# A change to a kernel

A Trainium2 kernel in raw Bass. Each change is traced through the code before it is run; then its result is given, and at the end why.

## The inputs

From the reference program:

~~~python
D_MODEL = 1024
BATCH = 1
SEQ = 256
DEPTH = 2
N_MIXERS = 2
N_HEADS = 16
HEAD_DIM = D_MODEL // N_HEADS
MOBA_BLOCK = 256
MOBA_TOPK = 3
Q_CHUNK = 32
ROPE_THETA = 10000.0
CONV_WIDTH = 3
D_FF = 2816
RMS_EPS = 1e-6
NEG_INF = -1e30
N_CONV_LAYERS = (DEPTH + 1) // 2
N_ATTN_LAYERS = DEPTH // 2
DEPTH_2 = 1
HEAD_DIM_2 = 64
Q_BLOCK = 128
EPS = 1e-6
NEG = -1e30
FORCE_SCORE = 1e4
SB_HEADS = 8
SB_W = SB_HEADS * HEAD_DIM_2
NSA_HEADS = 8
NSA_GROUPS = 2
NSA_HPG = NSA_HEADS // NSA_GROUPS
NSA_W = NSA_HEADS * HEAD_DIM_2
NSA_KV_W = NSA_GROUPS * HEAD_DIM_2
CMP_LEN = 32
CMP_STRIDE = 16
SEL_BLOCK = 64
SEL_TOPN = 4
WINDOW = 256
HGRN_HEADS = 4
HGRN_DK = 128
HGRN_DV = 128
HGRN_K_W = HGRN_HEADS * HGRN_DK
HGRN_V_W = HGRN_HEADS * HGRN_DV
HGRN_CHUNK = 64
N_BRANCH = 3
IN_SPLITS = (SB_W, SB_W, SB_W, NSA_W, 6 * NSA_KV_W, 3 * NSA_HEADS, HGRN_K_W, HGRN_K_W, HGRN_V_W, HGRN_V_W, N_BRANCH * D_MODEL)
IN_WIDTH = sum(IN_SPLITS)
PEER_HEADS = 8
PEER_NKEYS = 128
PEER_TOPK = 16
def setup_inputs(seed=0):
    out = dict(first_inputs(seed))
    for name, value in second_inputs(seed + 1).items():
        if name != "x":
            out[name + "_2"] = value
    return out
def setup_inputs(seed=0):
    import zlib
    import numpy as np
    out = dict(_drawn_inputs(seed))
    spreads = {}
    factors = {'ffn_norm': 3.174,
     'norm_mix_2': 6.92,
     'norm_ffn_2': 64.0,
     'nsa_cmp_pe_2': 31.928,
     'hgrn_norm_2': 24.224,
     'norm_final_2': 8.1}
    for name, (base, spread) in spreads.items():
        noise = np.random.default_rng([zlib.crc32(name.encode()), seed]).standard_normal(out[name].shape)
        drawn = base * np.exp(spread * noise) if base else spread * noise
        out[name] = jnp.asarray(drawn.astype(out[name].dtype))
    for name, factor in factors.items():
        out[name] = (out[name] * factor).astype(out[name].dtype)
    return out
~~~

## The kernel

This version passes the check below. Parts that the changes do not touch are left out, as marked.

~~~python
import numpy as np
import concourse.bass as bass
from concourse import mybir
F32 = mybir.dt.float32
F32R = mybir.dt.float32r
U32 = mybir.dt.uint32
ALU = mybir.AluOpType
ACT = mybir.ActivationFunctionType
AX = mybir.AxisListType
P = 128
T = 256
D = 1024
KD = D // P
FF = 2816
NF = FF // P
HD = 64
# ... lines 17 to 19 left out
RING = 3
LEVELS = [1 << l for l in range(8)]
NKEY = 128
TOPK = 16
# ... lines 24 to 43 left out
class Step:
    def __init__(self, s, stride=0, i=None):
        self.s, self.stride, self.i = s, stride, i
    def lin(self, a, b=0):
        v = a * self.s + b
        return v if self.i is None else self.i * (a * self.stride) + v
    def mod(self, n, a=1, b=0):
        assert self.i is None or (a * self.stride) % n == 0
        return (a * self.s + b) % n
    def div(self, n, a=1, b=0):
        assert self.i is None or (a * self.stride) % n == 0
        v = (a * self.s + b) // n
        return v if self.i is None else self.i * (a * self.stride // n) + v
class Chain:
    def __init__(self, eng, sem):
        self.eng, self.sem, self.n, self.per, self.i = eng, sem, 0, 0, None
    def mark(self, ins):
        ins.then_inc(self.sem, 1)
        self.n += 1
        return self.n
    def need(self, k=None):
        k = self.n if k is None else k
        self.eng.wait_ge(self.sem, k if self.i is None else self.i * self.per + k)
# ... lines 67 to 69 left out
def steps(eng, chain, lo, hi, body, fn, first=0, per=0):
    n = lo
    while n < min(first, hi):
        fn(Step(n))
        n += 1
    turns = (hi - n) // body
    if turns > 1:
        with eng.Fori(0, turns) as i:
            if chain is not None:
                at = chain.n
                chain.i, chain.per = i, per * body
            for u in range(body):
                fn(Step(n + u, body, i))
            if chain is not None:
                assert chain.n - at == per * body, (chain.n - at, per, body)
                chain.n = at + per * body * turns
                chain.i = None
        n += body * turns
    while n < hi:
        fn(Step(n))
        n += 1
def chunk_plan():
    at, out = 0, {}
    for name, n in [("sc", 4 * KD), ("ffn0", 3 * NF), ("qkv", 24), ("wo", KD), ("ffn1", 3 * NF),
                    ("p_split", 16), ("p_tok", 6), ("p_feat", 16), ("merge", 6 * KD),
                    ("pq", KD), ("peer", 2 * NKEY)]:
        out[name] = at
        at += n
# ... lines 98 to 103 stand in the diff
    def sb(name, shape, dt=F32):
        return nc.alloc_sbuf_tensor(name, shape, dt)
    base = (nc.sbuf_base + 63) // 64 * 64
    END = (nc.sbuf_usable_end - base) // 32 * 8
    names = {}
    def at(o, *dims, parts=P, dt=F32):
        n = int(np.prod(dims))
        assert o >= 0 and o + n <= END, (o, n, END)
        name = f"m{o}_{len(names)}"
        names[name] = 1
        v = nc.alloc_sbuf_tensor_at(name, [parts, n], dt, offset=base + 4 * o)[:, :]
        if len(dims) == 2:
            v = v.rearrange("p (a b) -> p a b", a=dims[0])
        elif len(dims) == 3:
            v = v.rearrange("p (a b c) -> p a b c", a=dims[0], b=dims[1])
        elif len(dims) == 4:
            v = v.rearrange("p (a b c d) -> p a b c d", a=dims[0], b=dims[1], c=dims[2])
        return v
    class Area:
        def __init__(self, at_, end=END):
            self.at, self.end = at_, end
        def take(self, *dims, parts=P, dt=F32):
            o = self.at
            self.at += (int(np.prod(dims)) + 7) // 8 * 8
            assert self.at <= self.end, (self.at, self.end)
            return at(o, *dims, parts=parts, dt=dt)
    l_ = Area(0)
    raw = l_.take(RING, D)
    w_hi, w_lo = l_.take(RING, D, dt=F32R), l_.take(RING, D, dt=F32R)
    x = l_.take(KD, T)
    h_hi, h_lo = l_.take(KD, T, dt=F32R), l_.take(KD, T, dt=F32R)
# ... lines 135 to 140 stand in the diff
    A0 = l_.at
    def con_(name, n=None):
        o = COFF[name]
        return cons[:, o:o + (n or dict(CPARTS)[name])]
    def par_(name, a, n=1):
        return tabs[:, bass.ds(a + POFF[name], n)]
    ident = con_("ident")
    ps = nc.alloc_psum_tensor("ps", [P, 8, 512], F32)
    acc = ps[:, 0:4, :]
    f_ = Area(END - 8 * T)
    conv_g, conv_u, copied, rope_a, rope_b = f_.take(T), f_.take(T), f_.take(2, T), f_.take(T), f_.take(T)
    silu_o, z_f = f_.take(T), f_.take(T)
    sg = at(END - 6 * T, 3, T)
    m_ = Area(A0)
# ... lines 155 to 157 left out
    O_ATT = m_.at
# ... lines 159 to 164 left out
    O_OT = m_.at
    oT_hi, oT_lo = m_.take(12, T, dt=F32R), m_.take(12, T, dt=F32R)
    O_HF = m_.at
    hfeat = m_.take(16, T)
    gates = m_.take(2, 24)
    wg_s = m_.take(KD, 24)
    SCR = m_.at
    sq, h_f = at(O_HF, KD, T), at(O_HF + KD * T, KD, T)
    c_ = Area(O_OT, O_HF)
# ... lines 174 to 177 left out
    ceT = at(O_ATT, 16, P, parts=CMP)
    s_ = Area(SCR)
# ... lines 180 to 182 left out
    g_ = Area(SCR)
    h_tmp, h_lf, h_k, h_lb = (g_.take(4, T) for _ in range(4))
    h_o = h_lb
    g2_ = Area(A0, O_ATT - 2 * D)
    lv_q, lv_k = g2_.take(2, 4 * P), g2_.take(2, 4 * P)
# ... lines 188 to 197 stand in the diff
    t_g = t_.take(16, TOPK)
# ... lines 199 to 211 stand in the diff
    s_cmp = sem("compression_loaded")
    s_keys = sem("sub_keys_loaded")
    keys_zeroed = sem("sub_keys_zeroed")
    ring_full = [sem(f"ring_full{r}") for r in range(RING)]
    chunk_done = sem("chunk_multiplied")
# ... lines 217 to 227 left out
    lo_done = [sem(f"chunk_lo_ready{r}") for r in range(RING)]
    z_full = sem("z_full_ready")
# ... lines 230 to 234 left out
    z_ready = sem("z_ready")
# ... lines 236 to 255 left out
    lv_widened, lv_exp, r_zeroed = sem("level_sums_widened"), sem("level_decays_ready"), sem("sums_behind_zeroed")
    lv_ready, lv_scored = sem("level_operands_ready"), sem("level_scores_ready")
    lv_values, lv_masked, lv_turned = sem("level_values_gathered"), sem("level_scores_masked"), sem("level_values_transposed")
# ... lines 259 to 266 stand in the diff
    HB = {"moba": 0, "sb": 16, "nsa0w": 24, "nsa0s": 28, "nsa1w": 32, "nsa1s": 36, "end": 40}
    MB = {b: b - 8 * (b > HB["sb"]) for b in HB.values()}
    TC = {"qkv": 0, "p_split": 24, "p_tok": 40, "p_feat": 46, "pq": 62}
    def bank(par, sub):
        return ps[:, 4 + 2 * par + sub // 2, (sub % 2) * T:(sub % 2) * T + T]
    def stream_all(sp):
        def one(st):
            r = st.mod(RING)
            if st.s >= RING:
                sp.wait_ge(lo_done[r], st.div(RING))
            sp.dma_start(raw[:, r, :], stream[st.lin(1), :, :]).then_inc(ring_full[r], 16)
        steps(sp, None, 0, NCH, RING, one, first=RING)
    def split_hi(act, st, a, b):
        if st.i is None and a * st.s + b >= NCH:
            return
        r = st.mod(RING, a, b)
        v = 16 * ((a * st.s + b) // RING + 1)
        act.wait_ge(ring_full[r], v if st.i is None else st.i * (16 * (a * st.stride // RING)) + v)
        nc.scalar.activation(w_hi[:, r, :], raw[:, r, :], ACT.Copy).then_inc(hi_done, 1)
    def split_lo(eng, ops, st, a, b):
        if st.i is None and a * st.s + b >= NCH:
            return
        r = st.mod(RING, a, b)
        eng.wait_ge(hi_done, st.lin(a, b + 1))
        ops.tensor_tensor(w_lo[:, r, :], raw[:, r, :], w_hi[:, r, :].bitcast(F32), ALU.subtract)\
            .then_inc(lo_done[r], 1)
    def walk_act(act, st, a, b):
        act.wait_ge(chunk_done, st.lin(a, b + 1))
        split_hi(act, st, a, b + RING)
    def walk_dve(dve, st, a, b):
        if st.mod(RING, a, b) < 2:
            split_lo(dve, nc.vector, st, a, b + RING)
    def range_act(act, lo, hi):
        steps(act, None, lo, hi, RING, lambda st: walk_act(act, st, 1, 0), first=lo + 1)
    def range_dve(dve, lo, hi):
        steps(dve, None, lo, hi, RING, lambda st: walk_dve(dve, st, 1, 0))
# ... lines 303 to 305 left out
    def arrived(pe, st, a, b):
        r = st.mod(RING, a, b)
        v = (a * st.s + b) // RING + 1
        pe.wait_ge(lo_done[r], v if st.i is None else st.i * (a * st.stride // RING) + v)
        return r
# ... lines 311 to 316 left out
    def up(pe, slot, out, k0=0, nk=KD, rhs=(h_hi, h_lo), r0=0, inc=True, hwait=None):
        for k in range(nk):
            if hwait is not None and k % 2 == 0:
                pe.wait_ge(h_part, hwait + k // 2 + 1)
            ins = exact(out, wt(slot, k0 + k), (rhs[0][:, r0 + k, :], rhs[1][:, r0 + k, :]), k == 0, k == nk - 1)
        if inc:
            ins.then_inc(chunk_done, 1)
    def down(pe, slot, src, first, final):
        for o in range(KD):
            ins = exact(acc[:, o // 2, (o % 2) * T:(o % 2) * T + T], wt(slot, o), src, first and o % 2 == 0,
                        final, skip_group_check=True)
        ins.then_inc(chunk_done, 1)
    def up_at(name, per, j, u):
        return per, CH[name] + u - (1 if j > 0 else 0)
    def down_at(name, per, n, j):
        return per, CH[name] + (per - 2 if j < n else -1)
# ... lines 333 to 338 left out
    def gated_pe(pe, name, n, ups, body, free, free_base, hb):
        def one(st):
            if st.s < n:
                if st.s >= 2:
                    pe.wait_ge(free, st.lin(1, free_base - 1))
                for u in range(ups):
                    up(pe, arrived(pe, st, *up_at(name, ups + 1, st.s, u)), bank(st.mod(2), u),
                       hwait=hb if st.s == 0 and u == 0 else None)
            if st.s >= 1:
                pe.wait_ge(z_ready, st.lin(1, ZB[name]))
                r = arrived(pe, st, *down_at(name, ups + 1, n, st.s))
                down(pe, r, (z_hi, z_lo), st.s == 1, st.s == n)
        steps(pe, None, 0, n, body, one, first=2)
        one(Step(n))
# ... lines 353 to 356 left out
    def norm_act(act, n, source, base, hb=None):
        for k in range(4):
            act.wait_ge(source, base + (k + 1 if source is x_part else 0))
# ... lines 360 to 367 left out
    def norm_dve(dve, dc, n, weight, hb=None):
# ... lines 369 to 375 left out
        for k in range(KD):
            ins = nc.vector.scalar_tensor_tensor(dst[:, k, :], x[:, k, :], par_(weight, k), rstd[:, :],
# ... lines 378 to 384 left out
        for k in range(4):
            dve.wait_ge(hi_part, hb + k + 1)
            nc.vector.tensor_tensor(h_lo[:, 2 * k:2 * k + 2, :], h_f[:, 2 * k:2 * k + 2, :],
                                    h_hi[:, 2 * k:2 * k + 2, :].bitcast(F32), ALU.subtract).then_inc(h_part, 1)
        dve.wait_ge(h_part, hb + 4)
    def split_z(dve, dc, st, name, per, n):
        dve.wait_ge(z_full, st.lin(1, ZB[name] + 1))
        if st.s >= 1:
            a, b = down_at(name, per, n, st.s)
            dve.wait_ge(chunk_done, st.lin(a, b + 1))
        dc.link(nc.vector.tensor_copy(z_hi, z_f))
        nc.vector.tensor_tensor(z_lo, z_f, z_hi.bitcast(F32), ALU.subtract).then_inc(z_ready, 1)
        if st.s >= 1:
            walk_dve(dve, st, a, b)
    def last_down_dve(dve, name, per, n):
        dve.wait_ge(chunk_done, CH[name] + per * n)
# ... lines 401 to 407 left out
    def ffn_dve(dve, dc, name, wname, sems0):
        n = NF
        def one(st):
# ... lines 411 to 413 left out
            dve.wait_ge(chunk_done, st.lin(a, b + 1))
            if st.s >= 1:
                dve.wait_ge(z_ready, st.lin(1, ZB[name]))
# ... lines 417 to 430 left out
            nc.vector.tensor_tensor(z_f, silu_o, conv_u, ALU.mult).then_inc(z_full, 1)
            split_z(dve, dc, st, name, 3, n)
        steps(dve, dc, 0, n, 2, one, first=2, per=5)
        last_down_dve(dve, name, 3, n)
    def ffn_act(act, name, sems0):
        def one(st):
            for u in range(2):
                walk_act(act, st, *up_at(name, 3, st.s, u))
            act.wait_ge(conv_g_done, st.lin(1, sems0 + 1))
            nc.scalar.activation(silu_o, conv_g, ACT.Silu).then_inc(silu_done, 1)
            if st.s >= 1:
                walk_act(act, st, *down_at(name, 3, NF, st.s))
        steps(act, None, 0, NF, 2, one, first=2)
        walk_act(act, Step(NF), *down_at(name, 3, NF, NF))
    def sc_dve(dve, dc):
        def one(st):
# ... lines 447 to 450 left out
            dve.wait_ge(chunk_done, st.lin(a, b + 1))
            dve.wait_ge(c_copied, st.lin(1, 1))
            if st.s >= 1:
                dve.wait_ge(z_ready, st.lin(1))
# ... lines 455 to 457 left out
            nc.vector.tensor_tensor(z_f, conv_g, bank(par, 0), ALU.mult).then_inc(z_full, 1)
# ... lines 459 to 461 left out
    def sc_act(act):
        def one(st):
            for u in range(2):
                walk_act(act, st, *up_at("sc", 4, st.s, u))
            if st.s >= 1:
                act.wait_ge(z_ready, st.lin(1))
            nc.scalar.activation(silu_o, bank(st.mod(2), 1), ACT.Copy).then_inc(c_copied, 1)
            walk_act(act, st, *up_at("sc", 4, st.s, 2))
            if st.s >= 1:
                walk_act(act, st, *down_at("sc", 4, KD, st.s))
        steps(act, None, 0, KD, 6, one)
        walk_act(act, Step(KD), *down_at("sc", 4, KD, KD))
    def project_pe(pe, name, n, tokens_out=False, skip=0, hb=None):
        def one(st):
# ... lines 476 to 480 left out
            if not tokens_out:
                up(pe, r, bank(par, 0), hwait=hb if st.s == 0 else None)
# ... lines 483 to 487 left out
            ins.then_inc(chunk_done, 1)
        steps(pe, None, skip, skip + n, 6, one, first=1 if hb is not None else 0)
    def copy_heads(act, ac, st, g, dst):
        src = bank(st.mod(2, 1, g), 0)
        nc.scalar.activation(dst[:, st.lin(2), :], src[0:HD, :], ACT.Copy)
        return nc.scalar.activation(dst[:, st.lin(2, 1), :], src[HD:P, :], ACT.Copy)
    def copy_tokens(act, ac, st, g, dst, skip):
        src = bank(st.mod(2, 1, g), 0).rearrange("p (c f) -> p c f", c=2)
# ... lines 496 to 498 left out
    def project_act(act, ac, name, n, copy, *args, skip=0):
        def one(st):
            act.wait_ge(chunk_done, st.lin(1, CH[name] + 1))
            copy(act, ac, st, TC[name], *args).then_inc(tile_copied, 1)
            split_hi(act, st, 1, CH[name] + RING)
        steps(act, None, skip, skip + n, 6, one)
    def qk_pe(pe):
# ... lines 506 to 511 left out
        def one(st):
            if st.s >= 2:
                pe.wait_ge(tile_copied, st.lin(1, -1))
            up(pe, arrived(pe, st, 1, CH["qkv"]), bank(st.mod(2), 0), hwait=8 if st.s == 0 else None)
            if st.s >= 1:
                swap(st)
        steps(pe, None, 0, 16, 6, one, first=4)
        swap(Step(16))
    def qk_act(act):
        def one(st):
            act.wait_ge(chunk_done, st.lin(1, CH["qkv"] + 1))
            if st.s >= 2:
                act.wait_ge(rope_done, st.lin(1, -1))
            nc.scalar.activation(copied[:, st.mod(2), :], bank(st.mod(2), 0), ACT.Copy).then_inc(tile_copied, 1)
            split_hi(act, st, 1, CH["qkv"] + RING)
        steps(act, None, 0, 16, 6, one, first=4)
    def qk_dve(dve, dc):
        def one(st):
            walk_dve(dve, st, 1, CH["qkv"])
            dve.wait_ge(rot_ready, st.lin(1, 1))
            if st.s >= 1:
                dve.wait_ge(rope_done, st.lin(1))
            dc.mark(nc.vector.tensor_tensor(rope_a, copied[:, st.mod(2), :], con_("cos"), ALU.mult))
            dc.link(nc.vector.tensor_tensor(rope_b, bank(st.mod(2), 2), con_("sin"), ALU.mult))
            nc.vector.tensor_tensor(heads[:, st.lin(2), :], rope_a[0:HD], rope_b[0:HD], ALU.add)
            nc.vector.tensor_tensor(heads[:, st.lin(2, 1), :], rope_a[HD:P], rope_b[HD:P],
                                    ALU.add).then_inc(rope_done, 1)
        steps(dve, dc, 0, 16, 6, one, first=4, per=2)
    def heads_pool(pool, base, n, q):
        def one(st):
            if base + st.s >= 2:
                pool.wait_ge(s_ready, st.lin(1, base - 1))
            nc.gpsimd.tensor_copy(a_q[:, st.mod(2), :], q(st)).then_inc(q_staged, 1)
        steps(pool, None, 0, n, 2, one, first=2)
# ... lines 546 to 570 left out
        def one(st):
            if st.s < n:
                scores(st)
            if 0 <= st.s - lag < n:
                turn(Step(st.s - lag, st.stride, st.i))
            if st.s - lag - 1 >= 0:
                values(Step(st.s - lag - 1, st.stride, st.i))
        steps(pe, None, 0, n, 2, one, first=lag + 1)
        for j in range(n, n + lag + 1):
            one(Step(j))
    def copy_weights(act, base, st):
# ... lines 582 to 584 left out
        nc.scalar.activation(a_t[:, st.mod(2), :], ps[:, 6 + st.mod(2), 0:SC3], ACT.Copy).then_inc(et_copied, 1)
# ... lines 586 to 599 left out
        steps(act, None, 0, n, 2, one, first=2)
        one(Step(n))
    def soft_dve(dve, dc, base, n, bias, out, marks):
        def score(st):
# ... lines 604 to 607 left out
            nc.vector.scalar_tensor_tensor(a_s[:, p, :], ps[:, 4 + p, 0:SC3], SCALE, bias(st), ALU.mult, ALU.add).then_inc(s_read, 1)
# ... lines 609 to 612 left out
        def rows(st):
# ... lines 614 to 617 left out
            out(st, ps[:, st.mod(2), 0:2 * HD].rearrange("p (c d) -> p c d", c=2)).then_inc(o_read, 1)
        def one(st):
            if st.s < n:
                score(st)
            if st.s >= 2:
                rows(Step(st.s - 2, st.stride, st.i))
        steps(dve, dc, 0, n, 2, one, first=2, per=marks)
        one(Step(n))
        one(Step(n + 1))
    def stick_act(act, ac, base, n):
# ... lines 628 to 635 left out
        def weight(st):
# ... lines 637 to 640 left out
            nc.scalar.activation(a_e[:, p, :], a_l[:, p, :], ACT.Exp).then_inc(e_ready, 1)
        def one(st):
            if st.s < n:
                soft(st)
            if 0 <= st.s - 1 < n:
                weight(Step(st.s - 1, st.stride, st.i))
            if st.s - 2 >= 0:
                copy_weights(act, base, Step(st.s - 2, st.stride, st.i))
        steps(act, ac, 0, n, 2, one, first=2, per=2)
        one(Step(n))
        one(Step(n + 1))
    def stick_dve(dve, dc, base, n, out):
        def mask(st):
# ... lines 654 to 657 left out
            nc.vector.scalar_tensor_tensor(a_s[:, p, :], ps[:, 4 + p, 0:SC3], SCALE, con_("strict"), ALU.mult, ALU.add).then_inc(s_read, 1)
        def logit(st):
# ... lines 660 to 669 left out
            nc.vector.tensor_tensor(a_l[:, p, :], a_s[:, p, :], a_c, ALU.subtract).then_inc(logit_ready, 1)
        def rows(st):
            dve.wait_ge(pv_ready, st.lin(1, base + 1))
            out(st, ps[:, st.mod(2), 0:2 * HD].rearrange("p (c d) -> p c d", c=2)).then_inc(o_read, 1)
        def one(st):
            if st.s < n:
                mask(st)
            if 0 <= st.s - 1 < n:
                logit(Step(st.s - 1, st.stride, st.i))
            if st.s - 3 >= 0:
                rows(Step(st.s - 3, st.stride, st.i))
        steps(dve, dc, 0, n, 2, one, first=4, per=3)
        for j in range(n, n + 3):
            one(Step(j))
    def head_cols(st, o=0):
# ... lines 685 to 695 left out
    def turn_out_act(act, base):
        for g in range(4):
            act.wait_ge(ot_ready, base + g + 1)
            nc.scalar.activation(oT_hi[:, 2 * g:2 * g + 2, :], ps[:, 4 + g, :].rearrange("p (a t) -> p a t", a=2),
                                 ACT.Copy).then_inc(ot_copied, 1)
    def turn_out_dve(dve, base):
        for g in range(4):
            dve.wait_ge(ot_copied, base + g + 1)
            nc.vector.tensor_tensor(oT_lo[:, 2 * g:2 * g + 2, :], ps[:, 4 + g, :].rearrange("p (a t) -> p a t", a=2),
                                    oT_hi[:, 2 * g:2 * g + 2, :].bitcast(F32), ALU.subtract).then_inc(ot_split, 1)
# ... lines 706 to 721 left out
    def cmp_dve(dve, dc):
# ... lines 723 to 726 left out
        for dst, hd in ((blk_k, 24), (blk_v, 26)):
            src = heads[:, hd:hd + 2, :].rearrange("p g (c l) -> p l g c", l=16)
            for half in range(2):
                ins = nc.vector.tensor_tensor(
# ... lines 731 to 752 left out
        for b in range(2):
            src = ps[:, 2 + b, :].rearrange("p (h c d) -> p h c d", h=4, c=2)
# ... lines 755 to 788 left out
    def cmp_act(act):
        act.wait_ge(cmp_pe_s, 1)
        nc.scalar.activation(kc.rearrange("p g c -> p (g c)"), ps[0:HD, 0, 0:32], ACT.Copy)
        nc.scalar.activation(vc.rearrange("p g c -> p (g c)"), ps[0:CMP, 1, 0:P], ACT.Copy).then_inc(cmp_act_s, 1)
        act.wait_ge(cmp_dve_s, 3)
        nc.scalar.activation(ce, ce, ACT.Exp).then_inc(cmp_act_s, 1)
        act.wait_ge(cmp_pe_s, 3)
        nc.scalar.activation(ceT.rearrange("p r t -> p (r t)"), ps[0:CMP, 4:8, :].rearrange("p b t -> p (b t)"),
                             ACT.Copy).then_inc(cmp_act_s, 1)
# ... lines 798 to 816 left out
    def hg_act(act, ac):
# ... lines 818 to 821 left out
        ac.link(nc.scalar.activation(h_tmp, h_tmp, ACT.Exp, scale=-1.0))
# ... lines 823 to 827 left out
        for lv, L in enumerate(LEVELS):
# ... lines 829 to 836 left out
            nc.scalar.activation(compact(lv_k[:, p, :], lv), halves(h_r, lv)[0], ACT.Exp).then_inc(lv_exp, 1)
# ... lines 838 to 840 left out
            nc.scalar.activation(lv_i[:, p, :], ps[:, 4 + p, :], ACT.Copy).then_inc(lv_copied, 1)
# ... lines 842 to 852 left out
    def hg_dve(dve, dc):
        dve.wait_ge(hg_act_s, 1)
        dc.link(nc.vector.scalar_tensor_tensor(h_lf, hf, 0.0, h_tmp, ALU.min, ALU.subtract))
        nc.vector.tensor_tensor(h_tmp, h_lf, hf, ALU.subtract).then_inc(hg_dve_s, 1)
# ... lines 857 to 865 left out
        def decay(lv):
# ... lines 867 to 870 left out
            nc.vector.tensor_tensor(k, k, halves(h_k, lv)[0], ALU.mult).then_inc(lv_ready, 1)
        def mask(lv):
# ... lines 873 to 876 left out
            src = ps[:, 2 + p, :].rearrange("p (a t) -> p a t", a=4)
            if lv < len(LEVELS) - 1:
                m = con_("pairs")[:, lv * P - P:lv * P] if lv else ident
                m = m.unsqueeze(1).broadcast_to([P, 4, P])
                ins = nc.vector.tensor_tensor(lv_a[:, p], src, m, ALU.mult)
# ... lines 882 to 886 left out
        nc.vector.tensor_tensor(h_o, hq, h_k, ALU.mult).then_inc(hg_dve_s, 1)
        dve.wait_ge(hg_pe_s, 1)
        nc.vector.tensor_tensor(h_o.rearrange("p a t -> p (a t)"), ps[:, 6:8, :].rearrange("p a t -> p (a t)"),
                                hi.rearrange("p a t -> p (a t)"), ALU.mult).then_inc(hg_dve_s, 1)
# ... lines 891 to 958 left out
    def merge_pe(pe):
        pe.wait_ge(hg_dve_s, 5)
        n = KD
        def one(st):
# ... lines 963 to 974 left out
            if st.s >= 1:
                pe.wait_ge(z_ready, st.lin(1, ZB["merge"]))
                down(pe, arrived(pe, st, 6, CH["merge"] + (4 if st.s < n else -1)), (z_hi, z_lo),
                     st.s == 1, st.s == n)
        steps(pe, None, 0, n, 1, one, first=2)
        one(Step(n))
    def merge_act(act):
        def one(st):
            for k in (0, 1, 2):
                walk_act(act, st, *merge_at(st.s, k))
            for i in range(3):
                if i == 2:
                    walk_act(act, st, *merge_at(st.s, 3))
                    walk_act(act, st, *merge_at(st.s, 4))
                if st.s >= 1:
                    act.wait_ge(branch_taken, st.lin(3, i - 2))
                nc.scalar.activation(sg[:, i, :], ps[:, 4 + i, 0:T], ACT.Sigmoid).then_inc(sg_ready, 1)
            if st.s >= 1:
                walk_act(act, st, *down_at("merge", 6, KD, st.s))
        steps(act, None, 0, KD, 1, one, first=2)
        walk_act(act, Step(KD), *down_at("merge", 6, KD, KD))
    def merge_dve(dve, dc):
        def one(st):
            if st.s >= 1:
                dve.wait_ge(z_ready, st.lin(1, ZB["merge"]))
            for k in (0, 1, 2):
                walk_dve(dve, st, *merge_at(st.s, k))
            for i in range(3):
                if i == 2:
                    walk_dve(dve, st, *merge_at(st.s, 3))
                    walk_dve(dve, st, *merge_at(st.s, 4))
                    dc.link(nc.vector.tensor_tensor(conv_g, conv_g, conv_u, ALU.add))
                dve.wait_ge(sg_ready, st.lin(3, i + 1))
                nc.vector.tensor_tensor(conv_u if i else conv_g, sg[:, i, :], ps[:, 4 + i, T:2 * T], ALU.mult)\
                    .then_inc(branch_taken, 1)
                dve.wait_ge(branch_taken, st.lin(3, i + 1))
            nc.vector.tensor_tensor(z_f, conv_g, conv_u, ALU.add).then_inc(z_full, 1)
# ... lines 1012 to 1017 stand in the diff
        for c in range(2):
            for a in range(PH):
                ins = nc.tensor.matmul(ps[:, 4 * c + a // 2, (a % 2) * T:(a % 2) * T + T], t_q[:, a, c * P:c * P + P],
                                       keys_s, start=True, stop=True)
                if a % 2:
                    ins.then_inc(tk_pe, 1)
    def peer_top_act(act):
        for b in range(8):
# ... lines 1026 to 1065 stand in the diff
        dc.mark(nc.vector.tensor_copy(t_wf[:, 1], t_wj))
# ... lines 1067 to 1145 stand in the diff
        @block.sync
        def _(sp):
            sp.dma_start(x[:, :, :], xT).then_inc(s_x, 16)
            sp.dma_start(tabs[:, :], par).then_inc(s_par, 16)
# ... lines 1150 to 1155 left out
        def _(pool):
            nc.gpsimd.memset(ones[:, :], 1.0).then_inc(s_ones, 1)
            pool.dma_start(wg_s, wg).then_inc(s_small, 16)
            range_pool(pool, 0, CH["wo"] + RING)
            pool.wait_ge(rope_done, 16)
            heads_pool(pool, HB["moba"], 16, lambda st: heads[:, st.lin(1), :])
            range_pool(pool, CH["wo"] + RING, CH["ffn1"] + RING)
            pool.wait_ge(chunk_done, CH["ffn1"])
# ... lines 1164 to 1167 left out
            range_pool(pool, CH["ffn1"] + RING, CH["merge"] + RING)
# ... lines 1169 to 1174 left out
            pool.wait_ge(chunk_done, CH["pq"])
            nc.gpsimd.memset(keys_s, 0.0).then_inc(keys_zeroed, 1)
            pool.wait_ge(keys_zeroed, 1)
            pool.dma_start(keys_s[0:HD, 0:NKEY], subk[0, :, :]).then_inc(s_keys, 16)
            pool.dma_start(keys_s[HD:P, NKEY:2 * NKEY], subk[1, :, :]).then_inc(s_keys, 16)
            range_pool(pool, CH["pq"] + RING, NCH)
        @block.tensor
        def _(pe):
# ... lines 1183 to 1192 left out
            heads_pe(pe, HB["moba"], 16, lambda st: heads[:, st.lin(1, 16), :],
                     lambda st, c: vtok[:, c, bass.ds(st.lin(HD), HD)], 1)
# ... lines 1195 to 1198 left out
            gated_pe(pe, "ffn1", NF, 2, 2, conv_u_done, NF, HP[3])
# ... lines 1200 to 1208 left out
            heads_pe(pe, HB["sb"], 8, lambda st: heads[:, st.lin(1, 8), :],
                     lambda st, c: vtok[:, c, bass.ds(st.lin(HD), HD)], 2)
# ... lines 1211 to 1214 left out
            turn_out_pe(pe, 4)
            hg_pe(pe)
            merge_pe(pe)
# ... lines 1218 to 1227 stand in the diff
            ac = Chain(act, act_c)
            for c in range(RING):
                split_hi(act, Step(c), 1, 0)
# ... lines 1231 to 1239 left out
            range_act(act, CH["wo"], CH["ffn1"])
# ... lines 1241 to 1252 left out
            turn_out_act(act, 4)
            hg_act(act, ac)
            merge_act(act)
# ... lines 1256 to 1262 stand in the diff
        def _(dve):
            dc = Chain(dve, dve_c)
            for c in range(2):
                split_lo(dve, nc.vector, Step(c), 1, 0)
# ... lines 1267 to 1275 left out
            range_dve(dve, CH["qkv"] + 16, CH["wo"])
            soft_dve(dve, dc, HB["moba"], 16, lambda st: con_("causal"), rows_soft, 1)
            turn_out_dve(dve, 0)
            range_dve(dve, CH["wo"], CH["ffn1"])
            dve.wait_ge(chunk_done, CH["ffn1"])
# ... lines 1281 to 1286 left out
            range_dve(dve, CH["p_split"], CH["merge"])
# ... lines 1288 to 1293 left out
            turn_out_dve(dve, 4)
            hg_dve(dve, dc)
            merge_dve(dve, dc)
# ... lines 1297 to 1304 stand in the diff
def constants():
    c = np.zeros((P, NCON), np.float32)
    def put(name, a):
# ... lines 1308 to 1310 left out
    put("ident", np.eye(P))
# ... lines 1312 to 1314 left out
    half = HD // 2
    inv = (10000.0 ** (-np.arange(half, dtype=np.float32) / np.float32(half))).astype(np.float32)
    ang = inv[p % half][:, None] * np.arange(T, dtype=np.float32)[None, :]
    ang = ang.astype(np.float32)
    put("cos", np.cos(ang))
    put("sin", np.sin(ang) * np.where(p % HD < half, -1.0, 1.0)[:, None])
    t = np.concatenate([np.broadcast_to(p[:, None], (P, P)), np.broadcast_to(p[:, None] + P, (P, T))], 1)
    k = np.concatenate([np.broadcast_to(np.arange(P)[None], (P, P)), np.broadcast_to(np.arange(T)[None], (P, T))], 1)
    put("causal", np.where(k <= t, 0.0, NEG))
    put("strict", np.where(k < t, 0.0, NEG))
    slopes = 2.0 ** (-(np.arange(8) + 1.0))
    tok = p[:, None, None, None] + P * np.arange(2)[None, None, :, None]
    dist = tok - (16 * np.arange(CMP)[None, None, None, :] + 31)
    ok = (dist >= 0) & (np.arange(CMP) < CMP - 1)
    put("cmpbias", np.where(ok, -slopes[None, :, None, None] * dist, NEG))
# ... lines 1330 to 1339 left out
def interleave(ups, downs):
    out = []
    for j in range(len(ups)):
        out += list(ups[j])
        if j:
            out.append(downs[j - 1])
    return out + [downs[-1]]
def lay_out(a):
# ... lines 1348 to 1350 left out
    s += interleave([(b[j], b[KD + j], b[2 * KD + j]) for j in range(KD)], w["sc_w_out"][0].reshape(KD, P, D))
    def ffn(i):
        b = up_chunks(w["ffn_w_up"][i], slice(None))
        return interleave([(b[j], b[NF + j]) for j in range(NF)], w["ffn_w_down"][i].reshape(NF, P, D))
    s += ffn(0)
    s += list(up_chunks(w["moba_w_qkv"][0], slice(None)))
    s += list(w["moba_w_o"][0].reshape(KD, P, D))
# ... lines 1358 to 1361 left out
    s += list(up_chunks(win[:, 0:1024], slice(None)))
    s += list(up_chunks(win[:, 1536:2048], slice(None)))
    for i in (0, 1, 2, 4):
        s += list(up_chunks(win[:, kv + i * P:kv + i * P + P], slice(None)))
    s += list(up_chunks(win[:, 1024:1536], slice(None)))
    for i in (3, 5):
        s += list(up_chunks(win[:, kv + i * P:kv + i * P + P], slice(None)))
    s += list(up_chunks(win[:, hg:hg + 2048], slice(None)))
# ... lines 1370 to 1373 left out
    s += interleave([(gm[j], gm[KD + j], np.concatenate([br[0][j], br[1][j]], 1), gm[2 * KD + j],
                      np.concatenate([br[2][j], pad], 1)) for j in range(KD)],
                    w["w_out_2"][0].reshape(KD, P, D))
# ... lines 1377 to 1383 stand in the diff
    par = np.zeros((P, NPAR), np.float32)
    def put(name, a):
        a = a.reshape(P, -1)
# ... lines 1387 to 1423 left out
~~~

## The check

Each version is built for the chip and then run in the instruction-level simulator with its race detector on. The run must end, and the outputs must be finite and agree with the reference within bounds. A version can fail by a data race, a semaphore race, a deadlock, NaN or inf, wrong values, a read of memory that it has not written, or a refusal by the build. The simulator fills memory that was never written with NaN and refuses most reads of bytes that still belong to an earlier tile.

## Change 1, to the kernel above

~~~diff
--- before.py
+++ after.py
@@ -98,6 +98,9 @@
     out["end"] = at
     return out
 CH = chunk_plan()
+UP0, DOWN0 = CH["peer"], CH["peer"] + NKEY
+HALF = NKEY // 2
+GT = 8
 def build(nc, stream, xT, par, con, alibi_t, wg, wcmpk, wcmpv, peT, subk, y):
     def sem(name):
         return nc.alloc_semaphore(name)
@@ -135,6 +138,7 @@
     z_hi, z_lo = l_.take(T, dt=F32R), l_.take(T, dt=F32R)
     tabs = l_.take(NPAR)
     ones = l_.take(T)
+    O_NORM = l_.at
     norm_t, rstd = l_.take(T), l_.take(T)
     O_CONS = l_.at
     cons = l_.take(NCON)
@@ -188,10 +192,12 @@
     lv_a, lv_i = g2_.take(2, 4, P), g2_.take(2, 4 * P)
     lv_v = g2_.take(2, 4 * P)
     h_c, h_r = h_lf, at(O_ATT, 4, T)
-    gmap = at(A0, T * NKEY)
-    assert A0 + T * NKEY <= END - 2 * T, (A0 + T * NKEY, END - 2 * T)
-    t_ = Area(A0)
+    emap = at(A0, NKEY, T)
+    assert A0 + T * NKEY <= END
+    t_ = Area(A0 + HALF * T, A0 + NKEY * T)
+    O_TQ = t_.at
     t_q, t_s = t_.take(PH, T), t_.take(32, NKEY)
+    t_1 = at(O_TQ, P, TOPK)
     t_b, t_if = t_.take(32, TOPK), t_.take(32, TOPK)
     t_i = t_.take(32, TOPK).bitcast(U32)
     t_c = t_.take(16, TOPK * TOPK)
@@ -199,13 +205,12 @@
     t_w, t_wi, t_wj = (t_.take(16, TOPK).bitcast(U32) for _ in range(3))
     t_wf = t_.take(2, 16, TOPK)
     t_m = t_.take(16, 1)
-    t_1 = t_.take(P, TOPK)
     t_key = t_.take(3, 2, P)
     keys_s = t_.take(2 * NKEY)
-    assert t_.at <= O_HF
     b_ = Area(O_CONS + COFF["swap"], O_CONS + COFF["rowok"])
     idx = b_.take(3, T)
-    hot_a, hot_b = b_.take(4, P), b_.take(4, P)
+    hot_b, hot_a = b_.take(GT, P), b_.take(GT, HALF)
+    ez = [(z_hi, z_lo), (at(O_NORM, T, dt=F32R), at(O_NORM + T, T, dt=F32R))]
     s_x = sem("x_loaded")
     s_par = sem("params_loaded")
     s_small = sem("gate_weights_loaded")
@@ -259,8 +264,8 @@
     lv_copied, lv_added = sem("level_values_copied"), sem("level_added")
     sg_ready, branch_taken = sem("merge_gate_ready"), sem("branch_taken")
     tk_pe, tk_act, tk_dve = sem("topk_tensor_stage"), sem("topk_scalar_stage"), sem("topk_vector_stage")
-    hot_ready, gm_done, gm_copied = sem("one_hots_ready"), sem("gate_map_ready"), sem("gate_map_copied")
-    gelu_done = sem("gelu_done")
+    hot_ready, gm_done, gm_taken = sem("one_hots_ready"), sem("gate_map_ready"), sem("gate_map_taken")
+    gelu_done, ez_hi = sem("gelu_done"), sem("gated_expert_hi")
     s_y = sem("y_stored")
     NCH = CH["end"]
     ZB = {"sc": 0, "ffn0": KD, "ffn1": KD + NF, "merge": KD + 2 * NF, "peer": 2 * KD + 2 * NF}
@@ -1012,6 +1017,12 @@
             split_z(dve, dc, st, "merge", 6, KD)
         steps(dve, dc, 0, KD, 1, one, first=2, per=2)
         last_down_dve(dve, "merge", 6, KD)
+    def peer_turn_pe(pe):
+        pe.wait_ge(tk_dve, 2)
+        for i in range(3):
+            for c in range(2):
+                ins = nc.tensor.transpose(ps[:, i, c * P:c * P + P], t_key[:, i, c, :], ident)
+        ins.then_inc(tk_pe, 1)
     def peer_scores_pe(pe):
         pe.wait_ge(tile_copied, TC["pq"] + KD)
         pe.wait_ge(s_keys, 32)
@@ -1026,40 +1037,36 @@
             act.wait_ge(tk_pe, b + 1)
             nc.scalar.activation(t_s[:, 4 * b:4 * b + 4, :], ps[:, b, :].rearrange("p (r k) -> p r k", r=4),
                                  ACT.Copy).then_inc(tk_act, 1)
-        act.wait_ge(tk_dve, 1)
-        nc.scalar.activation(t_g, t_g, ACT.Exp).then_inc(tk_act, 1)
-        act.wait_ge(tk_pe, 9)
-        nc.scalar.activation(idx, ps[:, 0:3, 0:T], ACT.Copy).then_inc(tk_act, 1)
-    def top16(dve, dc, rows, src, best, where, n):
+    def top16(dc, rows, src, best, where, us):
         for lo in range(0, rows, 8):
             rs = range(lo, min(lo + 8, rows))
-            for r in rs:
-                dc.mark(nc.vector.max(best[:, r, 0:8], src[:, r, :]))
-            dc.need()
-            for r in rs:
-                dc.mark(nc.vector.max_index(where[:, r, 0:8], best[:, r, 0:8], src[:, r, :]))
-            dc.need()
-            for r in rs:
-                dc.mark(nc.vector.match_replace(src[:, r, :], best[:, r, 0:8], src[:, r, :], -3e38))
-            dc.need()
-            for r in rs:
-                dc.mark(nc.vector.max(best[:, r, 8:16], src[:, r, :]))
-            dc.need()
-            for r in rs:
-                dc.mark(nc.vector.max_index(where[:, r, 8:16], best[:, r, 8:16], src[:, r, :]))
-            dc.need()
-    def peer_top_dve(dve, dc):
+            for at0 in (0, 8):
+                for r in rs:
+                    dc.mark(nc.vector.max(best[:, r, at0:at0 + 8], src[:, r, :]))
+                    yield us
+                dc.need()
+                for r in rs:
+                    dc.mark(nc.vector.max_index(where[:, r, at0:at0 + 8], best[:, r, at0:at0 + 8], src[:, r, :]))
+                    yield us
+                dc.need()
+                for r in rs if at0 == 0 else ():
+                    dc.mark(nc.vector.match_replace(src[:, r, :], best[:, r, 0:8], src[:, r, :], -3e38))
+                    yield us
+                dc.need()
+    def peer_top(dve, dc):
         dve.wait_ge(tk_act, 8)
-        top16(dve, dc, 32, t_s, t_b, t_i, NKEY)
+        yield from top16(dc, 32, t_s, t_b, t_i, 0.22)
         dc.link(nc.vector.tensor_copy(t_if, t_i))
+        yield 0.6
         for c in range(2):
             b = t_b.rearrange("p (c a h) k -> p c a h k", c=2, h=2)[:, c]
             dc.mark(nc.vector.tensor_tensor(
                 t_c[:, 8 * c:8 * c + 8, :].rearrange("p a (i j) -> p a i j", i=TOPK),
                 b[:, :, 0, :].unsqueeze(3).broadcast_to([P, PH, TOPK, TOPK]),
                 b[:, :, 1, :].unsqueeze(2).broadcast_to([P, PH, TOPK, TOPK]), ALU.add))
+            yield 2.2
         dc.need()
-        top16(dve, dc, 16, t_c, t_g, t_w, TOPK * TOPK)
+        yield from top16(dc, 16, t_c, t_g, t_w, 0.36)
         dc.mark(nc.vector.tensor_scalar(t_wi, t_w, 4, None, ALU.logical_shift_right))
         dc.link(nc.vector.tensor_scalar(t_wj, t_w, 15, None, ALU.bitwise_and))
         dc.mark(nc.vector.tensor_copy(t_wf[:, 0], t_wi))
@@ -1067,79 +1074,148 @@
         dc.mark(nc.vector.tensor_copy(t_m, t_g[:, :, 0:1]))
         dc.need()
         nc.vector.tensor_tensor(t_g, t_g, t_m.broadcast_to([P, 16, TOPK]), ALU.subtract).then_inc(tk_dve, 1)
+        yield 2.0
         for half in range(2):
             for c in range(2):
                 w = t_wf[:, half, 8 * c:8 * c + 8, :].rearrange("p a k -> p (a k)")
                 dc.link(nc.vector.tensor_tensor(t_1, con_("iota16").unsqueeze(1).broadcast_to([P, P, TOPK]),
                                                 w.unsqueeze(2).broadcast_to([P, P, TOPK]), ALU.is_equal))
+                yield 2.2
                 t14 = t_1.rearrange("p (a k) i -> p a k i", a=PH)
                 f = t_if.rearrange("p (c a h) k -> p c h a k", c=2, h=2)[:, c, half]
                 dc.link(nc.vector.tensor_tensor(t14, t14, f.unsqueeze(2).broadcast_to([P, PH, TOPK, TOPK]), ALU.mult))
+                yield 2.2
                 dc.link(nc.vector.tensor_reduce(t_key[:, half, c, :], t_1, AX.X, ALU.add))
+                yield 2.2
         dve.wait_ge(tk_act, 9)
         dc.link(nc.vector.tensor_reduce(t_m, t_g, AX.X, ALU.add))
         dc.link(nc.vector.reciprocal(t_m, t_m))
         nc.vector.tensor_tensor(t_key[:, 2, :, :].rearrange("p c (a k) -> p (c a) k", a=PH), t_g,
                                 t_m.broadcast_to([P, 16, TOPK]), ALU.mult).then_inc(tk_dve, 1)
-    def peer_turn_pe(pe):
-        pe.wait_ge(tk_dve, 2)
-        for i in range(3):
-            for c in range(2):
-                ins = nc.tensor.transpose(ps[:, i, c * P:c * P + P], t_key[:, i, c, :], ident)
-        ins.then_inc(tk_pe, 1)
-    def gmap_dve(dve, dc):
+        yield 1.0
+    def emap_of(half, st):
+        v = emap[:, half * HALF:half * HALF + HALF, bass.ds(st.lin(GT), GT)]
+        return v.rearrange("p a t -> p t a")
+    NB = T // GT
+    def hots(dve, dc, half, st):
+        if half or st.s >= 1:
+            dve.wait_ge(gm_done, st.lin(1, NB * half))
+        tok = bass.ds(st.lin(GT), GT)
+        sa, sb_ = [P, GT, HALF], [P, GT, P]
+        iota = con_("iota")
+        dc.mark(nc.vector.tensor_tensor(hot_a, iota[:, half * HALF:half * HALF + HALF].unsqueeze(1).broadcast_to(sa),
+                                        idx[:, 0, tok].unsqueeze(2).broadcast_to(sa), ALU.is_equal))
+        nc.vector.tensor_tensor(hot_b, iota.unsqueeze(1).broadcast_to(sb_),
+                                idx[:, 1, tok].unsqueeze(2).broadcast_to(sb_), ALU.is_equal)
+        dc.need()
+        nc.vector.tensor_tensor(hot_a, hot_a, idx[:, 2, tok].unsqueeze(2).broadcast_to(sa), ALU.mult)\
+            .then_inc(hot_ready, 1)
+    def take_gates(dve, half, st):
+        dve.wait_ge(gm_done, st.lin(1, NB * half + 1))
+        v = emap_of(half, st)
+        nc.vector.tensor_tensor(v, v, ps[:, 6 + st.mod(2), :].rearrange("p (t a) -> p t a", t=GT), ALU.mult)\
+            .then_inc(gm_taken, 1)
+    def gates_of_batch_pe(pe, half, st):
+        pe.wait_ge(hot_ready, st.lin(1, NB * half + 1))
+        if half or st.s >= 2:
+            pe.wait_ge(gm_taken, st.lin(1, NB * half - 1))
+        for q in range(GT):
+            ins = nc.tensor.matmul(ps[:, 6 + st.mod(2), q * HALF:q * HALF + HALF], hot_b[:, q, :], hot_a[:, q, :],
+                                   start=True, stop=True)
+        ins.then_inc(gm_done, 1)
+    def prev(st):
+        return Step(st.s - 1, st.stride, st.i)
+    def expert_up_pe(pe, st, a, b):
+        if a * st.s + b >= 2:
+            pe.wait_ge(gelu_done, st.lin(a, b - 1))
+        up(pe, arrived(pe, st, a, b + UP0), ps[:, 4 + st.mod(2, a, b), 0:T])
+    def expert_down_pe(pe, st, a, b):
+        pe.wait_ge(z_ready, st.lin(a, b + ZB["peer"] + 1))
+        n = a * st.s + b
+        down(pe, arrived(pe, st, a, b + DOWN0), ez[st.mod(2, a, b)], n == 0, n == NKEY - 1)
+    def peer_pe(pe):
+        pe.wait_ge(tk_act, 8)
+        steps(pe, None, 0, HALF, 6, lambda st: expert_up_pe(pe, st, 1, 0), first=2)
+        peer_turn_pe(pe)
+        def second(st):
+            for u in range(2):
+                expert_up_pe(pe, st, 2, HALF + u)
+            gates_of_batch_pe(pe, 0, st)
+        steps(pe, None, 0, NB, 6, second, first=2)
+        def third(st):
+            for u in range(2):
+                expert_down_pe(pe, st, 2, u)
+            gates_of_batch_pe(pe, 1, st)
+        steps(pe, None, 0, NB, 6, third, first=2)
+        steps(pe, None, HALF, NKEY - 1, 6, lambda st: expert_down_pe(pe, st, 1, 0))
+        expert_down_pe(pe, Step(NKEY - 1), 1, 0)
+    def peer_act(act):
+        def one(st):
+            act.wait_ge(chunk_done, st.lin(1, UP0 + 1))
+            nc.scalar.activation(emap[:, st.lin(1), :], ps[:, 4 + st.mod(2), 0:T], ACT.Gelu).then_inc(gelu_done, 1)
+            split_hi(act, st, 1, UP0 + RING)
+        steps(act, None, 0, 48, 6, one)
+        act.wait_ge(tk_dve, 1)
+        nc.scalar.activation(t_g, t_g, ACT.Exp).then_inc(tk_act, 1)
+        steps(act, None, 48, HALF, 6, one)
+        act.wait_ge(tk_pe, 9)
+        nc.scalar.activation(idx, ps[:, 0:3, 0:T], ACT.Copy).then_inc(tk_act, 1)
+        steps(act, None, HALF, NKEY, 6, one)
+        def z(st):
+            if st.s >= 2:
+                walk_act(act, st, 1, DOWN0 - 2)
+            nc.scalar.activation(ez[st.mod(2)][0], emap[:, st.lin(1), :], ACT.Copy).then_inc(ez_hi, 1)
+        act.wait_ge(gm_taken, NB)
+        steps(act, None, 0, HALF, 6, z, first=2)
+        act.wait_ge(gm_taken, 2 * NB)
+        steps(act, None, HALF, NKEY - RING, 6, z)
+        for n in range(NKEY - RING, NKEY):
+            z(Step(n))
+        for n in (NKEY, NKEY + 1):
+            walk_act(act, Step(n), 1, DOWN0 - 2)
+    def peer_dve(dve, dc):
+        done, us = 0, 0.0
+        for price in peer_top(dve, dc):
+            us += price
+            while done < HALF and us >= 1.8 * (done + 1):
+                walk_dve(dve, Step(done), 1, UP0)
+                done += 1
+        range_dve(dve, UP0 + done, UP0 + HALF)
         dve.wait_ge(tk_act, 10)
-        def one(st):
-            p = st.mod(2)
-            if st.s >= 2:
-                dve.wait_ge(gm_done, st.lin(1, -1))
-            for q in range(2):
-                nc.vector.tensor_scalar(hot_a[:, 2 * p + q, :], con_("iota"), idx[:, 0, bass.ds(st.lin(2, q), 1)],
-                                        idx[:, 2, bass.ds(st.lin(2, q), 1)], ALU.is_equal, ALU.mult)
-                ins = nc.vector.tensor_scalar(hot_b[:, 2 * p + q, :], con_("iota"), idx[:, 1, bass.ds(st.lin(2, q), 1)],
-                                              None, ALU.is_equal)
-            ins.then_inc(hot_ready, 1)
-        steps(dve, dc, 0, T // 2, 2, one, first=2)
-    def gmap_pe(pe):
-        def one(st):
-            p = st.mod(2)
-            pe.wait_ge(hot_ready, st.lin(1, 1))
-            if st.s >= 2:
-                pe.wait_ge(gm_copied, st.lin(1, -1))
-            for q in range(2):
-                ins = nc.tensor.matmul(ps[:, 4 + p, q * P:q * P + P], hot_b[:, 2 * p + q, :], hot_a[:, 2 * p + q, :],
-                                       start=True, stop=True)
-            ins.then_inc(gm_done, 1)
-        steps(pe, None, 0, T // 2, 2, one, first=2)
-    def gmap_act(act):
-        def one(st):
-            act.wait_ge(gm_done, st.lin(1, 1))
-            nc.scalar.activation(gmap[:, bass.ds(st.lin(2 * NKEY), 2 * NKEY)], ps[:, 4 + st.mod(2), 0:2 * P],
-                                 ACT.Copy).then_inc(gm_copied, 1)
-        steps(act, None, 0, T // 2, 2, one, first=2)
-    def peer_act(act):
-        def one(st):
-            a, b = up_at("peer", 2, st.s, 0)
-            act.wait_ge(chunk_done, st.lin(a, b + 1))
-            if st.s >= 1:
-                act.wait_ge(z_full, st.lin(1, ZB["peer"]))
-            nc.scalar.activation(silu_o, bank(st.mod(2), 0), ACT.Gelu).then_inc(gelu_done, 1)
-            split_hi(act, st, a, b + RING)
-            if st.s >= 1:
-                walk_act(act, st, *down_at("peer", 2, NKEY, st.s))
-        steps(act, None, 0, NKEY, 6, one, first=3)
-    def peer_dve(dve, dc):
-        g3 = gmap.rearrange("p (t a) -> p t a", a=NKEY)
-        dve.wait_ge(gm_copied, T // 2)
-        def one(st):
-            walk_dve(dve, st, *up_at("peer", 2, st.s, 0))
-            dve.wait_ge(gelu_done, st.lin(1, 1))
-            if st.s >= 1:
-                dve.wait_ge(z_ready, st.lin(1, ZB["peer"]))
-            nc.vector.tensor_tensor(z_f.unsqueeze(2), silu_o.unsqueeze(2), g3[:, :, bass.ds(st.lin(1), 1)], ALU.mult)\
-                .then_inc(z_full, 1)
-            split_z(dve, dc, st, "peer", 2, NKEY)
-        steps(dve, dc, 0, NKEY, 6, one, first=3, per=1)
+        def second(st):
+            hots(dve, dc, 0, st)
+            for u in range(2):
+                walk_dve(dve, st, 2, UP0 + HALF + u - 1) if st.s or u else None
+            if st.s >= 1:
+                take_gates(dve, 0, prev(st))
+        steps(dve, dc, 0, NB, 6, second, first=1, per=1)
+        walk_dve(dve, Step(NKEY - 1), 1, UP0)
+        take_gates(dve, 0, Step(NB - 1))
+        def z_rest(st, a, b):
+            p = st.mod(2, a, b)
+            dve.wait_ge(ez_hi, st.lin(a, b + 1))
+            nc.vector.tensor_tensor(ez[p][1], emap[:, st.lin(a, b), :], ez[p][0].bitcast(F32), ALU.subtract)\
+                .then_inc(z_ready, 1)
+        z_rest(Step(0), 1, 0)
+        def third(st, last=False):
+            z_rest(st, 2, 1)
+            hots(dve, dc, 1, st)
+            if st.s >= 1:
+                walk_dve(dve, st, 2, DOWN0 - 1)
+            if not last:
+                z_rest(st, 2, 2)
+            walk_dve(dve, st, 2, DOWN0)
+            if st.s >= 1:
+                take_gates(dve, 1, prev(st))
+        steps(dve, dc, 0, NB - 1, 6, third, first=1, per=1)
+        third(Step(NB - 1), last=True)
+        take_gates(dve, 1, Step(NB - 1))
+        def fourth(st):
+            z_rest(st, 1, 0)
+            walk_dve(dve, st, 1, DOWN0 - 1)
+        steps(dve, None, HALF, NKEY - RING, 6, fourth)
+        for n in range(NKEY - RING, NKEY):
+            fourth(Step(n))
         dve.wait_ge(chunk_done, NCH)
     HP = {0: 0, 1: 4, 2: 8, 3: 12, 5: 16, 6: 20}
     with nc.Block() as block:
@@ -1218,10 +1294,7 @@
             norm_pe(pe, 24)
             project_pe(pe, "pq", KD, hb=HP[6])
             peer_scores_pe(pe)
-            peer_turn_pe(pe)
-            gmap_pe(pe)
-            pe.wait_ge(gm_copied, T // 2)
-            gated_pe(pe, "peer", NKEY, 1, 6, gelu_done, 0, None)
+            peer_pe(pe)
             norm_pe(pe, 28)
         @block.scalar
         def _(act):
@@ -1256,7 +1329,6 @@
             norm_act(act, 6, x_part, 16, HP[6])
             project_act(act, ac, "pq", KD, copy_feat, t_q)
             peer_top_act(act)
-            gmap_act(act)
             peer_act(act)
             norm_act(act, 7, x_part, 20)
         @block.vector
@@ -1297,8 +1369,6 @@
             residual_dve(dve, dc)
             norm_dve(dve, dc, 6, "ffn2", HP[6])
             range_dve(dve, CH["pq"], CH["peer"])
-            peer_top_dve(dve, dc)
-            gmap_dve(dve, dc)
             peer_dve(dve, dc)
             residual_dve(dve, dc)
             norm_dve(dve, dc, 7, "fin2")
@@ -1377,7 +1447,7 @@
     s += list(up_chunks(w["peer_w_q_2"][0], slice(None)))
     u = w["peer_u_2"][0].reshape(NKEY, NKEY, KD, P).transpose(0, 3, 2, 1).reshape(NKEY, P, D)
     v = w["peer_v_2"][0].reshape(NKEY, NKEY, D)
-    s += interleave([(u[j],) for j in range(NKEY)], v)
+    s += list(u) + list(v)
     stream = np.empty((len(s), P, D), np.float32)
     for i, c in enumerate(s):
         stream[i] = c
~~~

### Trace

1. The hunks in diff order.
   - `UP0`, `DOWN0`, `HALF = 64`, `GT = 8` are added.
   - `O_NORM` names the start of `norm_t, rstd`.
   - `gmap` becomes `emap` [128, T]. `t_` moves to `A0 + HALF*T .. A0 + NKEY*T`, `t_1` overlays `t_q`, `hot_a`/`hot_b` change shape, and `ez` is a pair of z buffers whose second half overlays the norm tiles.
   - Semaphores: `gm_copied` goes; `gm_taken` and `ez_hi` come.
   - `peer_turn_pe` moves. `peer_top_act` loses the Exp and the idx copy. `top16` and `peer_top` become generators.
   - The peer bodies are rewritten: ups in banks 4 and 5, gates in banks 6 and 7, downs in banks 0 to 3.
   - The engine programs call `peer_pe`, `peer_act`, `peer_dve`.
   - The stream holds all u chunks, then all v chunks.

2. Chunk numbers. `chunk_plan` gives sc 0, ffn0 32, qkv 98, wo 122, ffn1 130, p_split 196, p_tok 212, p_feat 218, merge 234, pq 282, peer 290, end 546. So `UP0 = 290` and `DOWN0 = 418`. The stream `list(u) + list(v)` matches: 128 ups, then 128 downs.

3. Space. In `t_`: `t_q` 2048, `t_s` 4096, `t_b`/`t_if`/`t_i` 1536, `t_c` 4096, `t_g` 256, three of 256, `t_wf` 512, `t_m` 16, `t_key` 768, `keys_s` 256. That is 14352 words against 16384, so it fits. `t_1` needs 2048 words, exactly `t_q`. `b_` needs 768 + 1024 + 512 = 2304 words; the sizes between `swap` and `rowok` are left out.

4. Is `t_1` written over `t_q` while the scores still read it? `peer_top` starts with `dve.wait_ge(tk_act, 8)`, which follows all eight score groups. Closed. Does `emap` overwrite live `t_` tiles? Experts 0 to 63 write the lower half, below `t_`. Expert 64 follows `act.wait_ge(tk_pe, 9)`, which PE gives after `tk_dve` 2, the last DVE use of the area. Closed. `keys_s` now lies at A0 + 14096 + 16384 = A0 + 30480, and the pool clears it at `chunk_done` 282, possibly while norm 6 uses `sq` and `h_f` at `O_HF`. The lines that fix `O_HF` are left out, so this stays unproved.

5. First phase: can the priced interleave block? Before `tk_dve` 1 the prices sum to 160*0.22 + 0.6 + 4.4 + 80*0.36 = 69.0, so walks 0 to 37 are issued. ACT stops for `tk_dve` 1 only after expert 47, and its splits reach walk 47. No cycle. Before `dve.wait_ge(tk_act, 9)` the sum is 97.4, so walks 0 to 53 are issued. They need experts up to 53, which ACT does after the Exp, whose wait is already met. `range_dve` then covers walks 54 to 63, whose splits ACT makes before it waits for `tk_pe` 9. Closed.

6. Second phase, trip s. DVE `hots(0, s)` waits `gm_done` s. PE gives it after up 63+2s, which needs low parts from walks up to 60+2s, issued in trip s-1. Walk 64+2s needs expert 64+2s, whose up follows gates s-1. That batch needs `hot_ready` s and `gm_taken` s-2, both given. At s=31 the walks are 125 and 126, then `walk_dve(dve, Step(NKEY - 1), 1, UP0)` does 127. `take_gates(0, 0)` reads gelu rows 0 to 63: up 65 waited `gelu_done` 64 before batch 0. Closed.

7. Reuse of `ez`. `z(n)` for n >= 2 calls `walk_act(act, st, 1, DOWN0 - 2)`, which waits for down n-2, so both parts of `ez[n%2]` are free. `z_rest(n)` waits `ez_hi` n+1, and PE waits `ZB["peer"] + n + 1`. Counts agree.

8. High parts in the last half. Experts up to 127 split chunks up to 290+127+3 = 420 = DOWN0+2. `z(n)` splits DOWN0-2+n+3 = DOWN0+n+1. So `z(2)` makes DOWN0+3, and `z(63)` makes DOWN0+64 = 482, leaving `hi_done` at 483. `z(64)` would make 483 and raise it to 484, but it stands behind `act.wait_ge(gm_taken, 2 * NB)`, that is 64.

9. Third phase, a middle trip s=10. `z_rest(21)` needs `z(21)`, behind down 19. `hots(1, 10)` waits `gm_done` 42, given by batch (1, 9). `walk_dve(.., 2, DOWN0 - 1)` has index 20+417 = 437, and 437 % 3 = 2, so DVE skips it. `z_rest(22)` needs `z(22)`, behind down 20, whose low part came from walk 17 and whose z came in trip 9. `walk_dve(.., 2, DOWN0)` needs chunk DOWN0+23, split by `z(22)`. `take_gates(1, 9)` waits `gm_done` 42. It all moves.

10. Does the last trip, `third(Step(NB - 1), last=True)` with s=31, still find its high parts? `z_rest(63)` is met by `z(63)`. `hots(1, 31)` waits `gm_done` 63, met. `walk_dve(.., 2, DOWN0 - 1)` has index 61+418 = 479, and 479 % 3 = 2, so DVE skips it. `z_rest(64)` is skipped by `last`. Then `walk_dve(dve, st, 2, DOWN0)` has index 62+418 = 480, and 480 % 3 = 0, so the guard `< 2` admits it. `split_lo` gets b = 421 and issues `eng.wait_ge(hi_done, st.lin(a, b + 1))`, which is 62 + 422 = 484.

11. Who raises `hi_done` from 483 to 484? Only ACT in `z(64)`, by step 8, and that needs `gm_taken` 64. The increments so far: 32 for half 0, and in half 1 the trips s=1..30 took batches 0 to 29, so 62. Batch 30 is taken at the end of `third(31)`, after the blocked walk, and batch 31 by the call after that. Both are later in DVE's own program, and no other engine increments `gm_taken`.

12. Could the slot skip rescue it? The pool handles only slot 2, and chunk 483 is in slot 0, so DVE meets the wait. PE can finish downs up to 63 and gate batch (1, 31), which waits `gm_taken` 62, but then waits for `z_ready` of down 64. DVE waits for ACT's split, ACT waits for DVE's gate takes. The cycle does not depend on timing.

13. The remaining tail: `fourth` walks DOWN0+63 onward, consistent with the splits, but is never reached. Gate banks 6 and 7 are separate from up banks 4 and 5, and `gm_taken` guards their reuse.

14. Weighing. The certain fault is the ring of waits in the last trip of the third phase: `hi_done` stays at 483 against 484 while `gm_taken` stays at 62 against 64. The unproved placements in steps 3 and 4 rank below it. The forecast is that the run stops with DVE, ACT and then PE waiting for ever.

Verdict before the run: it deadlocks (chance of passing: 4 in 100).

### Result

The version deadlocked.

~~~text
DeadlockException: Deadlock detected!
simulate(): machine quiescent with 9 timeline(s) still parked — deadlock:
  Core 0: DVE waits for ACT, ACT waits for DVE.
  The program has branches, so an instruction said to be still to come may never run.
  Core 0: DVE is stuck at I-11825 (TensorTensor, kernel.py:296): chunk_hi_ready (Sem120) is 483 and must be >= 484. ACT I-8830 (Activation, kernel.py:290) would add 1, but comes 4 instructions after I-8816, where ACT is stuck; 8 more instructions would add to it.
  Core 0: ACT is stuck at I-8816 (RegisterMove, just after kernel.py:1167): gate_map_taken (Sem176) is 62 and must be >= 64. DVE I-11827 (TensorTensor, kernel.py:1116) would add 1, but comes 1 instruction after I-11825, where DVE is stuck; 1 more instruction would add to it.
  Core 0: PE is stuck at I-12009 (FusedRegOps, just before kernel.py:317): z_ready (Sem130) is 124 and must be >= 125. DVE I-11840 (TensorTensor, kernel.py:1197) would add 1, but comes 7 instructions after I-11825, where DVE is stuck; 9 more instructions would add to it.
  Core 0: SP is stuck at I-11963 (FusedRegOps, just before kernel.py:282): chunk_lo_ready0 (Sem121) is 161 and must be >= 162. DVE I-11825 (TensorTensor, kernel.py:296) would add 1, but DVE is stuck at it; 2 more instructions would add to it.
~~~

## Trying a fix

Steps 10 to 12 found it: DVE wants chunk_hi_ready 484 and has 483, ACT wants gate_map_taken 64 and has 62. The new last trip walks chunk 483 too early. The repair must put both remaining gate takes before that walk; the walk itself must stay.

~~~diff
--- before.py
+++ after.py
@@ -1205,5 +1205,5 @@
             if not last:
                 z_rest(st, 2, 2)
-            walk_dve(dve, st, 2, DOWN0)
+                walk_dve(dve, st, 2, DOWN0)
             if st.s >= 1:
                 take_gates(dve, 1, prev(st))
@@ -1211,4 +1211,5 @@
         third(Step(NB - 1), last=True)
         take_gates(dve, 1, Step(NB - 1))
+        walk_dve(dve, Step(NB - 1), 2, DOWN0)
         def fourth(st):
             z_rest(st, 1, 0)
~~~

Batch 31 needs only downs 62 and 63, hot_ready 64 and gm_taken 62, all available, so DVE reaches gm_taken 64. ACT then runs z(64), raising hi_done to 484, and the moved walk passes before fourth asks for 485. The low-part order and chain marks are unchanged. The remaining risk is the unreached tail, the final norm over shared tiles, or wrong values that the deadlock hid. Chance of passing: 85 in 100.

The patched version passed the check.

The run confirms that the patched version ends and agrees with the reference; it was not run on a chip. The patch cures the cycle.

The text before the patch says "The repair must put both remaining gate takes before that walk". That is not the only repair: ACT could run the `walk_act` of `z(64)` before it waits for the gates.

## Why change 1 failed

The deciding rule comes from the code: each engine runs its program in order, so two engines may not each wait for an increment that stands behind the other's wait. That order is the same on every schedule, so a chip would hang too; not run.

Before the change the whole gate map was copied before the first expert chunk was multiplied, so no gate count stood behind a split of the expert loop.

The trace in hindsight. The forecast before the run was right. Steps 8, 10 and 11 decided it, and the message agrees with them.

Step 6 is false in one phrase: "low parts from walks up to 60+2s, issued in trip s-1". Trip t issues walks 63+2t and 64+2t, so walk 60+2s belongs to trip s-2. That is earlier than stated, so its closing holds.

Step 12's "The pool handles only slot 2" rests on the left-out `range_pool`; the message confirms that DVE stands at this split. The placements left open in steps 3 and 4 are not touched by the repair, and the patched version ran with them under the race detector, which settles them for the simulator.

To carry over. When one engine's step both prepares a later ring chunk and consumes data behind a phase-wide wait, check at the phase's last trip that the preparation does not stand behind a count whose final increments the other engine makes only after it needs that chunk.
